# A change to a kernel

A Trainium2 kernel in raw Bass. Each change is traced through the code before it is run; then its result is given, and at the end why.

## The inputs

From the reference program:

~~~python
D_MODEL = 1024
BATCH = 1
SEQ = 128
DEPTH = 1
DEC_BATCH = 1
DEC_SEQ = 512
PAST_LEN = 128
GRID_W = 64
H_ATT = 8
HEAD_DIM = 64
D_ATT = H_ATT * HEAD_DIM
D_HYENA = 512
D_MIX = D_ATT + D_HYENA
D_IN = 3 * D_ATT + 3 * D_HYENA
NA_ROWS = 8
NA_COLS = 16
Q_BLOCK = 128
SHORT_CONV = 3
FILTER_BANDS = 16
EMB_DIM = 1 + 2 * FILTER_BANDS
FILTER_FF = 64
DECAY_TARGET = 1e-2
FAST_DECAY_PCT = 0.3
SLOW_DECAY_PCT = 1.5
MIN_DECAY = math.log(DECAY_TARGET) / SLOW_DECAY_PCT
MAX_DECAY = math.log(DECAY_TARGET) / FAST_DECAY_PCT
N_GROUPS = 4
EXPERTS_PER_GROUP = 4
N_EXPERTS = N_GROUPS * EXPERTS_PER_GROUP
TOP_K = 2
D_EXPERT = 512
N_MOD = 6
EPS = 1e-6
NEG_INF = -1e30
kernel_name = "hybrid_na_hyena_hmoe_diffusion_step"
f32 = jnp.float32
~~~

The reference program's inputs, by name, type and shape:

~~~text
x_prompt: float32 [1, 128, 1024]
x_sample: float32 [1, 512, 1024]
cache_k: float32 [1, 1, 128, 8, 64]
cache_v: float32 [1, 1, 128, 8, 64]
c: float32 [1, 1024]
c_ctx: float32 [1024]
w_ada: float32 [1, 1024, 6144]
b_ada: float32 [1, 6144]
norm1_g: float32 [1, 1024]
w_in: float32 [1, 1024, 3072]
rpb: float32 [1, 8, 15, 31]
conv_w: float32 [1, 3, 1536]
conv_b: float32 [1, 1536]
filt_w1: float32 [1, 33, 64]
filt_b1: float32 [1, 64]
filt_w2: float32 [1, 64, 64]
filt_b2: float32 [1, 64]
filt_w3: float32 [1, 64, 1024]
filt_freq: float32 [1, 64]
hyena_skip: float32 [1, 512]
gnorm_att: float32 [1, 512]
gnorm_hyena: float32 [1, 512]
w_out: float32 [1, 1024, 1024]
norm2_g: float32 [1, 1024]
router_grp_w: float32 [1, 1024, 4]
router_grp_b: float32 [1, 4]
router_exp_w: float32 [1, 1024, 16]
router_exp_b: float32 [1, 16]
w_gate: float32 [1, 16, 1024, 512]
w_up: float32 [1, 16, 1024, 512]
w_down: float32 [1, 16, 512, 1024]
final_g: float32 [1024]
~~~

## The kernel

This version passes the check below. Parts that the changes do not touch are left out, as marked.

~~~python
import math
from contextlib import ExitStack
import numpy as np
import concourse.bass as bass
from concourse import mybir
F32 = mybir.dt.float32
F16 = mybir.dt.float16
F32R = mybir.dt.float32r
I32 = mybir.dt.int32
U32 = mybir.dt.uint32
ALU = mybir.AluOpType
ACT = mybir.ActivationFunctionType
AX = mybir.AxisListType.X
P = 128
D = 1024
KT = D // P
LAT, CTX = 512, 128
TOK = LAT + CTX
NT = TOK // P
CT = NT - 1
H, DH = 8, 64
# ... lines 22 to 27 left out
NE = NG * EPG
# ... lines 29 to 36 left out
CAP = 128
# ... lines 38 to 45 left out
def psum_jobs():
    jobs = []
    turn = [0]
    def add(name, eng, bank=None):
        if bank is None:
            bank = turn[0] % 6
# ... lines 52 to 155 left out
def program(nc, a, outs):
    ctx = ExitStack()
    with ctx:
        def sb(name, shape, dt=F32):
            return ctx.enter_context(nc.sbuf_tensor(name, shape, dt))
        def sem(name):
            return ctx.enter_context(nc.semaphore(name))
        bank = [ctx.enter_context(nc.psum_tensor(f"bank{i}", [P, 512], F32)) for i in range(8)]
# ... lines 164 to 172 left out
        hT = part("hT", 84, [P, KT, TOK], F32)
        hTh, hTl = part("hTh", 64, [P, KT, TOK]), part("hTl", 84, [P, KT, TOK])
        WP = [[part(f"WP{c}{r}", kb, [P, QW]) for r, kb in enumerate(kbs)] for c, kbs in enumerate(WIN_KB)]
        WH = part("WH", 128, [P, HALVES, 4, QW])
        slot_kb = [0, 16, 32, 48, 164, 180]
        slot = [part(f"slot{i}", kb, [P, 4 * QW], F32)[:, :] for i, kb in enumerate(slot_kb)]
        WL = [part(f"WL{i}", kb, [P, 4, QW]) for i, kb in enumerate(slot_kb)]
        big = sb("big", [P, 198 * KB])
        def at(kb, *shape):
            n = int(np.prod(shape))
            v = big[:, int(kb * KB):int(kb * KB) + n]
            if len(shape) == 1:
                return v
            names = "abcd"[:len(shape)]
            return v.rearrange(f"p ({' '.join(names)}) -> p {' '.join(names)}",
                               **{x: s for x, s in zip(names[1:], shape[1:])})
        x = at(64, NT, D)
        s_flt, d_flt = at(104, NT, CH), at(114, NT, CH)
        dec = at(124, NT, CH)
        zf = at(134, TOK)
        mw3 = at(136.5, 2 * CH)
        mh = [at(140.5, TOK), at(143, TOK)]
        KR, KI = at(147, NT, CH), at(157, NT, CH)
        mtmp = [at(167, TOK), at(169.5, TOK)]
        fbuf = at(172, 2, CH)
        xn = at(178, NT, D)
# ... lines 199 to 206 left out
        hyoT = at(104, CB, TOK)
        sq = at(178, CB, TOK)
        t1 = at(140, 2, TOK)
        QT, KTt = at(114.25, CB, TOK), at(124.5, CB, TOK)
# ... lines 211 to 220 left out
        attT = at(186, CB, TOK)
        gt1 = at(84, 2, D)
        G2 = at(92, 2, D)
        SH2 = [at(180, D), at(100, D)]
        wtmp = at(122.25, 2, 2, 512)
        h2 = at(130.5, 2, D)
        h2T = at(138.5, 2, KT, P)
        xg = at(84, 2, D)
        hid = at(104, FE)
        sil = at(106, FE)
# ... lines 231 to 237 stand in the diff
        mrow = [at(151, 2, 512)[0:2], at(108, 2, 512)[0:2]]
        g2row = at(112, 512)[0:2]
        ckT = sb("ckT", [P, CB, P])
        craw = at(176, CH)
        cv = at(196, CH)
        cond = sb("cond", [P, KT, 2])
        scond = sb("scond", [P, KT, 2])
        csig = sb("csig", [P, KT, 2])
        mcol = sb("mcol", [P, 2, KT, 2])
        g1c = sb("g1c", [P, KT])
        cwb = sb("cwb", [P, 3, CB, 4])
        chn = sb("chn", [P, 3, CB])
        mlp_c = sb("mlp_c", [FF, 3])
        mlp_f = sb("mlp_f", [FF, 2])
        w12 = sb("w12", [FF, 2, FF])
        bmask = sb("bmask", [P, NT])
        maskb = sb("maskb", [P, 3, 3 * NA_COLS])
        dftp = sb("dftp", [P, 4, P])
# ... lines 256 to 262 stand in the diff
        rmx = sb("rmx", [P, 4])
        nmx = sb("nmx", [P, 4])
        rsum = sb("rsum", [P, 4])
        rinv = sb("rinv", [P, 4])
# ... lines 267 to 282 stand in the diff
        drained = {"act": sem("act_bank_drained"), "dve": sem("dve_bank_drained")}
        chunk_in = [sem(f"chunk_in{i}") for i in range(NRING)]
        in_mlp, in_dec, in_cond, in_small, in_x, in_base, in_ctx = (
            sem(n) for n in ("in_mlp", "in_dec", "in_cond", "in_small", "in_x", "in_base", "in_ctx"))
# ... lines 287 to 289 left out
        gt1_in, g2_in, sh2_in, tail_in = sem("gt1_in"), sem("g2_in"), sem("sh2_in"), sem("tail_in")
# ... lines 291 to 311 left out
        epsb = sb("epsb", [P, 1])
# ... lines 313 to 316 left out
        gather_go = sem("gather_go")
        sel_ok, idx_full, idx_ok = sem("sel_ok"), sem("idx_full"), sem("idx_ok")
# ... lines 319 to 321 left out
        used = [sem(f"weight_used_{w}") for w in ("gate", "up", "down")]
        xgT_full, xh_ok, xl_ok = sem("xgT_full"), sem("xgT_high_ok"), sem("xgT_low_ok")
        sil_ok, hid_ok = sem("silu_ok"), sem("hid_ok")
# ... lines 325 to 331 stand in the diff
        strip_ok = sem("strip_ok")
        y_cpA, y_cpD = sem("y_copied_act"), sem("y_copied_dve")
        f_cmb, f_rt, f_ok, f_out = sem("f_cmb"), sem("f_rt"), sem("f_ok"), sem("f_out")
        def full(eng, *name):
            eng.wait_ge(pe_full, JOB[name] + 1)
            return bank[JOBS[JOB[name]][1]]
# ... lines 338 to 341 left out
        def wait_past(eng, sema, count):
            if not isinstance(count, int) or count > 0:
                eng.wait_ge(sema, count)
        def win_high(act, c, r):
            i = PROJ[c][1]
            act.wait_ge(chunk_in[i % NRING], 16 * (i // NRING + 1))
            act.copy(WP[c][r][:, :], slot[i % NRING][:, r * QW:(r + 1) * QW]).then_inc(wp_high, 1)
# ... lines 349 to 353 left out
        def expert_steps(eng, p, step):
            for m in range(3):
                step(p, m // 2, m % 2, m)
            with eng.Fori(1, pairs - 2) as i:
                step(p, i, 1)
                step(p, i + 1, 0)
            for m in range(NE - 3, NE + 1):
                step(p, m // 2, m % 2, m)
# ... lines 362 to 370 left out
        def turned_h2(act, b):
            for g in range(2):
# ... lines 373 to 375 left out
                drain(act.copy(h2T[:, b % 2, 4 * g:4 * g + 4, :].rearrange("p a b -> p (a b)"), bk[:, :]), "h2T", b, g)
# ... lines 377 to 385 left out
        pairs = NE // 2
        block = ctx.enter_context(nc.Block())
        @block.sync
        def _(sp):
            sp.dma_start(zf[0:EMB, :], a["zf"]).then_inc(in_mlp, 16)
            sp.dma_start(w12[0:EMB, 0, :], a["w1"]).then_inc(in_mlp, 16)
            sp.dma_start(w12[:, 1, :], a["w2"]).then_inc(in_mlp, 16)
            sp.dma_start(mlp_c[:, :], a["mlp_c"]).then_inc(in_mlp, 16)
            sp.dma_start(mw3[0:FF, :], a["w3"]).then_inc(in_mlp, 16)
            def load_chunk(i):
                if i >= NRING:
                    full(sp, *LAST_JOB[i - NRING])
# ... lines 398 to 400 left out
                sp.dma_start(chunk_view(i), src).then_inc(chunk_in[i % NRING], 16)
            load_chunk(0)
            sp.dma_start(dec, a["dec"].rearrange("(t p) n -> p t n", p=P)).then_inc(in_dec, 16)
            sp.dma_start(bmask[:, :], a["bmask"]).then_inc(in_dec, 16)
            load_chunk(1)
            sp.dma_start(x, a["x"].rearrange("(t p) n -> p t n", p=P)).then_inc(in_x, 16)
            load_chunk(2)
            sp.dma_start(dftp[:, :, :], a["dftp"]).then_inc(in_dft, 16)
            for i in range(3, NCH):
                load_chunk(i)
            full(sp, "V", NT - 1)
            sp.dma_start(x, a["x"].rearrange("(t p) n -> p t n", p=P)).then_inc(in_x, 16)
            wg, wu, wd = a["w_gate"], a["w_up"], a["w_down"]
            def load_expert(e, s, ended=None):
                for j, w in enumerate((wg, wu, wd)):
                    if ended is not None:
                        sp.wait_ge(used[j], ended * 4)
                    src = w[bass.ds(e, 1), :, :] if not isinstance(e, int) else w[e:e + 1, :, :]
                    n = 512 if j < 2 else 1024
                    src = src.rearrange("a (k p) n -> p (a k) n", p=P)
                    sp.dma_start(slot[3 * s + j].rearrange("p (k n) -> p k n", n=n), src)\
                      .then_inc(ew_in[3 * s + j], 16)
            full(sp, *LAST_JOB[-1])
            load_expert(0, 0)
            sp.wait_ge(h2_ok, NT)
            load_expert(1, 1)
            with sp.Fori(1, pairs) as i:
                for s in range(2):
                    load_expert(i * 2 + s, s, i * 2 + (s - 1))
            sp.wait_ge(route_ok, 1)
            v = sp.value_load(over[0:1, 0:1])
            with sp.If(v > 0):
                with sp.Fori(1, NT) as t:
# ... lines 434 to 439 stand in the diff
            sp.wait_ge(f_out, 16 * NT)
            sp.wait_ge(kv_out, 32)
        @block.gpsimd
        def _(pool):
            n_chain = [0]
            def link(ins):
                n_chain[0] += 1
                ins.then_inc(pool_chain, 1)
                pool.wait_ge(pool_chain, n_chain[0])
# ... lines 449 to 452 left out
            link(pool.affine_select(out=tri[:, :], in_=ones[:, :], compare_op=ALU.is_gt, fill=0.0,
                                    base=0, pattern=[[1, P]], channel_multiplier=-1))
            pool.memset(over[:, :], 0).then_inc(consts_ok, 1)
# ... lines 456 to 462 stand in the diff
            for r in range(ROWS):
                pool.dma_start(base[r * NA_COLS:(r + 1) * NA_COLS].rearrange("p h r c -> p h (r c)"),
                               a["rpb"][:, :, (NA_ROWS - 1 - r) * 3 * NA_COLS:(2 * NA_ROWS - 1 - r) * 3 * NA_COLS])\
                    .then_inc(in_base, 16)
            link(pool.memset(Tm, 0.0))
            pool.wait_ge(in_small, 5 * 16)
            pool.wait_ge(in_base, 16 * ROWS)
            def load_modulations():
# ... lines 471 to 474 left out
                for c in range(2):
                    for dst, v, s_in in ((gt1[:, c, :], 2, gt1_in), (G2[:, c, :], 4, g2_in), (SH2[c], 3, sh2_in)):
                        pool.dma_start(dst, m_dram[c:c + 1, v * D:(v + 1) * D].rearrange("a n -> (a n)")
                                       .partition_broadcast(P)).then_inc(s_in, 16)
            for u in range(CT * H):
# ... lines 480 to 483 left out
                kind = 0 if b == 0 else 2 if b == CT - 1 else 1
                for j, t in enumerate(kts):
# ... lines 486 to 488 left out
                    in1 = maskb[:, kind, dt * NA_COLS:(dt + 1) * NA_COLS].unsqueeze(1)\
                        .broadcast_to([P, NA_ROWS, NA_COLS])
# ... lines 491 to 499 left out
            for b in range(NT):
                for n in range(2):
# ... lines 502 to 504 left out
                    link(pool.tensor_tensor(w, w, gt1[:, b // CT, n * 512:(n + 1) * 512], ALU.mult))
# ... lines 506 to 510 left out
            pool.wait_ge(h2_out[0], 16 * 3)
            pool.wait_ge(h2_out[1], 16 * 2)
            def gather(n, s):
                pool.wait_ge(idx_ok, n + 1)
# ... lines 515 to 522 stand in the diff
                                   .partition_broadcast(P)).then_inc(tail_in, 16)
                pool.dma_start(fg, a["fg"].partition_broadcast(P)).then_inc(tail_in, 16)
            def one_pass(p, then=None):
                for s in range(2):
# ... lines 527 to 556 stand in the diff
            def link(ins):
                n_chain[0] += 1
                ins.then_inc(act_chain, 1)
                act.wait_ge(act_chain, n_chain[0])
# ... lines 561 to 572 left out
            for layer in range(2):
                act.wait_ge(sin_arg, layer + 1)
                act.activation(mh[layer][0:FF, :], mtmp[0][0:FF, :], ACT.Sin).then_inc(sin_ok, 1)
                if layer == 0:
                    b = full(act, "ckT")
                    drain(act.copy(ckT[:, :, :].rearrange("p a b -> p (a b)"), b[:, :]), "ckT")
# ... lines 579 to 581 left out
            for t in range(NT):
                link(act.activation(xn[:, t, :], x[:, t, :], ACT.Square, scale=1.0 / 32.0,
                                    accum_out=ss[:, 0, t:t + 1]))
            act.wait_ge(consts_ok, 2)
            act.activation(ss[:, 1, :], ss[:, 0, :], ACT.Sqrt, bias=epsb[:, :]).then_inc(x_rt, 1)
            for kt in range(NT):
                for ri, K in enumerate((KR, KI)):
                    b = full(act, "kf", kt, ri)
                    drain(act.copy(K[:, kt, :], b[:, :]), "kf", kt, ri)
                if kt == 0:
                    act.wait_ge(x_rs, 1)
                act.activation(xn[:, kt, :], x[:, kt, :], ACT.Copy, scale=ss[:, 2, kt:kt + 1]).then_inc(xn_ok, 1)
# ... lines 594 to 596 left out
            for k in range(KT):
                have(act, "xT", k)
                act.copy(hTh[:, k, 0:LAT], hT[:, k, 0:LAT]).then_inc(hTh_ok, 1)
# ... lines 600 to 602 left out
            act.copy(hTh[:, :, LAT:TOK], hT[:, :, LAT:TOK]).then_inc(hTh_ok, 1)
            for c in range(3):
                for cb in range(CB):
# ... lines 606 to 611 left out
                    drain(act.copy(dst, b[:, :].rearrange("p (b r c) -> p b r c", r=ROWS, c=NA_COLS)), "hy", c, cb)
# ... lines 613 to 617 left out
                drain(act.copy(ustrip[:, :, LAT + 2:LAT + 2 + CTX],
                               b[:, :].rearrange("p (a n) -> p a n", n=CTX)), "hyp", c)
                have(act, "hyp", c)
                for cb in range(CB):
# ... lines 622 to 624 left out
                    act.activation(dst, ustrip[:, cb, 1:UW - 2], ACT.Identity, scale=cwb[:, HYROW[c], cb, 1:2],
                                   bias=cwb[:, HYROW[c], cb, 3:4]).then_inc(tap_ok, 1)
            for t in range(NT):
                b = full(act, "zT", t)
                drain(act.copy(zt[:, t, :], b[:, :]), "zT", t)
# ... lines 630 to 652 left out
            for cb in range(CB):
                act.activation(hyoT[:, cb, :], hyoT[:, cb, :], ACT.Copy, scale=chn[:, 1, cb:cb + 1]).then_inc(hg_ok, 1)
            have(act, "invp")
            act.dma_start(cv, a["cv"]).then_inc(in_ctx, 16)
            for ch, dst, scale in (("q", QT, DH ** -0.5), ("k", KTt, 1.0)):
                for cb in range(CB):
                    b = full(act, ch, cb)
                    drain(act.activation(dst[:, cb, 0:LAT], b[:, :], ACT.Copy, scale=scale), ch, cb)
# ... lines 661 to 666 left out
                drain(act.activation(dst[:, :, LAT:TOK], b[:, :].rearrange("p (a n) -> p a n", n=CTX), ACT.Copy,
                                     scale=scale), ch + "p")
            for t in range(NT):
                b = full(act, "V", t)
                drain(act.copy(V[:, t, :], b[:, :]), "V", t)
            b = full(act, "nk")
            drain(act.copy(nkb, b[:, :]), "nk")
            have(act, "nk")
            act.dma_start(outs["v"], V[:, CT, :]).then_inc(kv_out, 16)
# ... lines 676 to 684 left out
            def probs_turned(u):
# ... lines 686 to 689 left out
                drain(act.copy(PT[:, u % 2, 0:nk, :].rearrange("p a b -> p (a b)"), b[:, 0:nk * P]), "pt", u)
# ... lines 691 to 701 left out
            act.activation(ss[:, 6, :], ss[:, 5, :], ACT.Sqrt, scale=1.0 / CH, bias=epsb[:, :]).then_inc(att_rt, 1)
            att_squares(NT - 1)
            have(act, "ast", NT - 1)
            act.activation(ss[:, 4, :], ss[:, 3, :], ACT.Sqrt, scale=1.0 / CH, bias=epsb[:, :]).then_inc(att_rt, 1)
            for b in range(NT + 2):
                if b > 1:
                    turned_h2(act, b - 2)
                if b < NT:
                    act.wait_ge(wt2_ok, 2 * b + 2)
                    link(act.activation(sqd, x[:, b, :], ACT.Square, scale=1.0 / 32.0, accum_out=ss[:, 0, b:b + 1]))
                    act.activation(ss[:, 1, b:b + 1], ss[:, 0, b:b + 1], ACT.Sqrt, bias=epsb[:, :]).then_inc(n_rt, 1)
            act.wait_ge(route_e, 1)
            act.activation(R[:, 1, :, 0:NG], R[:, 0, :, 0:NG], ACT.Exp).then_inc(route_a, 1)
            act.wait_ge(route_e, 2)
            act.activation(R[:, 9, :, 0:1], R[:, 8, :, 0:1], ACT.Exp).then_inc(route_a, 1)
            def high_parts(w, n, s, freed, count):
                act.wait_ge(ew_in[3 * s + w], (n - s) * 8 + 16)
                for r in range(4):
                    if freed is not None:
                        wait_past(act, freed, count + (r + 1))
                    act.copy(WH[:, high_half(w, s), r, :], quarter(s, w, r)).then_inc(high_ok[w], 1)
            def rows_high(n):
                for g in range(2):
                    act.wait_ge(xgT_full, n * 2 + (g + 1))
                    act.copy(xgTh[:, 4 * g:4 * g + 4, :].rearrange("p a b -> p (a b)"), bank[g][:, :]).then_inc(xh_ok, 1)
            def step(p, i, s, m=None):
                n = (i + p * pairs) * 2 + s
                if m == 0:
                    high_parts(1, n, s, None, 0)
                elif m == 1:
                    high_parts(1, n, s, used[0], (n - 1) * 4)
                elif m != NE:
                    high_parts(1, n, s, used[2], (n - 2) * 4)
                if m != NE:
                    act.wait_ge(used[0], n * 4 + 4)
                    wait_past(act, hid_ok, n)
                    act.activation(sil, bank[2][:, :], ACT.Silu).then_inc(sil_ok, 1)
                if m != 0:
                    act.wait_ge(hidT_full, n)
                    act.copy(hidTh[:, :, :].rearrange("p a b -> p (a b)"), bank[4][:, :]).then_inc(hh_ok, 1)
                    if m == NE:
                        high_parts(2, n - 1, 1 - s, used[1], (n - 1) * 4)
                    else:
                        high_parts(2, n - 1, 1 - s, used[0], n * 4)
                if m is None or m + 1 < NE:
                    rows_high(n + 1)
                    high_parts(0, n + 1, 1 - s, used[1], n * 4)
                if m != 0:
# ... lines 750 to 758 stand in the diff
            def one_pass(p):
                wait_past(act, used[2], p * (NE * 4))
                high_parts(0, p * NE, 0, None, 0)
# ... lines 762 to 779 stand in the diff
                    link(act.activation(sqd, x[:, q, :], ACT.Square, scale=1.0 / 32.0, accum_out=ss[:, 0, q:q + 1]))
                    act.activation(ss[:, 1, q:q + 1], ss[:, 0, q:q + 1], ACT.Sqrt, bias=epsb[:, :]).then_inc(f_rt, 1)
        @block.vector
        def _(dve):
            n_chain = [0]
            def link(ins):
                n_chain[0] += 1
                ins.then_inc(dve_chain, 1)
                dve.wait_ge(dve_chain, n_chain[0])
# ... lines 789 to 805 left out
            for layer in range(2):
# ... lines 807 to 809 left out
                for i, (lo, hi) in enumerate(((0, LAT), (LAT, TOK))):
# ... lines 811 to 837 left out
            drain(dve.scalar_tensor_tensor(out=mcol[:, 0], in0=mc[:, 1], scalar=1.0,
                                           in1=g1c[:, :].unsqueeze(2).broadcast_to([P, KT, 2]),
# ... lines 840 to 842 left out
            dve.reciprocal(ss[:, 2, :], ss[:, 1, :]).then_inc(x_rs, 1)
# ... lines 844 to 846 left out
            def input_low(k):
                dve.wait_ge(hTh_ok, k + 1)
                part = (slice(None), k, slice(0, LAT)) if k < KT else (slice(None), slice(None), slice(LAT, TOK))
# ... lines 850 to 931 left out
            drain(dve.tensor_copy(ss[:, 5, :], b[:, 0:NT]), "hst")
            have(dve, "hst")
            dve.tensor_copy(rsh[:, 1, :], ss[:, 5, :]).then_inc(hrt, 1)
            for r in range(4):
                win_low(dve, 5, r)
            def scores(u):
# ... lines 938 to 943 left out
                else:
                    dve.wait_ge(tm_ok, CT * H)
# ... lines 946 to 973 left out
            def stat(b):
                bk = full(dve, "ast", b)
                drain(dve.tensor_copy(ss[:, 3, b:b + 1], bk[:, b:b + 1]), "ast", b)
# ... lines 977 to 990 left out
            link(dve.reciprocal(rsh[:, 1, :], ss[:, 6, :]))
            dve.wait_ge(att_rt, 2)
            link(dve.reciprocal(rsh[:, 0, :], ss[:, 4, :]))
            def modulated(b):
                c = b // CT
                dve.wait_ge(n_rt, b + 1)
                link(dve.reciprocal(ss[:, 2, b:b + 1], ss[:, 1, b:b + 1]))
# ... lines 998 to 1000 left out
                link(dve.scalar_tensor_tensor(out=h2[:, b % 2, :], in0=x[:, b, :], scalar=ss[:, 2, b:b + 1],
# ... lines 1002 to 1006 left out
            dve.wait_ge(in_small, 80)
# ... lines 1008 to 1029 left out
            def r4(i):
                return R[:, i, :, 0:NG]
            def r1(i):
                return R[:, i, :, 0:1]
            def over4(v):
                return v.broadcast_to([P, NT, NG])
            def first_max(val, mx, out, tmp, low):
                link(dve.tensor_reduce(mx, val, AX, ALU.max))
                link(dve.tensor_tensor(out, val, over4(mx), ALU.is_equal))
                link(dve.scalar_tensor_tensor(out=tmp, in0=out, scalar=-float(NG),
                                              in1=iota[:, 0:NG].unsqueeze(1).broadcast_to([P, NT, NG]),
                                              op0=ALU.mult, op1=ALU.add))
                link(dve.tensor_reduce(low, tmp, AX, ALU.min))
# ... lines 1043 to 1047 left out
            prod = R[:, 10].rearrange("p t (g j) -> p t g j", j=EPG)
            link(dve.tensor_tensor(prod, el, r4(3).unsqueeze(3).broadcast_to([P, NT, NG, EPG]), ALU.mult))
            link(dve.tensor_reduce(r4(6), prod.rearrange("p t g j -> p t j g"), AX, ALU.add))
# ... lines 1051 to 1053 left out
            dve.tensor_tensor(r1(8), r1(12), r1(2), ALU.subtract).then_inc(route_e, 1)
            A1, A2, A = R[:, 13], R[:, 14], R[:, 15]
            for dst, j1 in ((A1, 7), (A2, 11)):
                link(dve.tensor_tensor(dst.rearrange("p t (g j) -> p t g j", j=EPG),
# ... lines 1058 to 1063 stand in the diff
            have(dve, "rank")
            link(dve.scalar_tensor_tensor(out=rankm[:, :, :], in0=rk, scalar=1.0, in1=A, op0=ALU.add, op1=ALU.mult))
# ... lines 1066 to 1077 stand in the diff
                    part = slice(4 * g, 4 * g + 4)
                    dve.tensor_tensor(xgTl[:, part, :].rearrange("p a b -> p (a b)"), bank[g][:, :],
                                      xgTh[:, part, :].rearrange("p a b -> p (a b)").bitcast(F32), ALU.subtract)\
                       .then_inc(xl_ok, 1)
# ... lines 1082 to 1086 left out
            def step(p, i, s, m=None):
                n = (i + p * pairs) * 2 + s
                more = m is None or m + 2 < NE
                if more:
                    slots_of(n + 2, i * 2 + (s + 2), s)
                if m != NE:
                    low_parts(1, n, s)
                if m != 0:
                    dve.wait_ge(hh_ok, n)
                    dve.tensor_tensor(hidTl[:, :, :].rearrange("p a b -> p (a b)"), bank[4][:, :],
                                      hidTh[:, :, :].rearrange("p a b -> p (a b)").bitcast(F32), ALU.subtract)\
                       .then_inc(hl_ok, 1)
                    low_parts(2, n - 1, 1 - s)
                if m != NE:
                    dve.wait_ge(used[1], n * 4 + 4)
# ... lines 1102 to 1108 stand in the diff
                    low_parts(0, n + 1, 1 - s)
                if m != 0:
                    dve.wait_ge(used[2], n * 4)
                    wait_past(dve, y_out[1 - s], (n - 1 - (1 - s)) * 8)
                    dve.tensor_copy(yout[:, 1 - s, 512:1024], bank[6][:, :]).then_inc(y_cpD, 1)
            def rest_of_routing():
                dve.wait_ge(route_a, 2)
                link(dve.tensor_reduce(r1(5), r4(1), AX, ALU.add))
                link(dve.reciprocal(r1(5), r1(5)))
                link(dve.tensor_scalar(r1(2), r1(9), 1.0, None, ALU.add))
                link(dve.reciprocal(r1(2), r1(2)))
# ... lines 1120 to 1135 stand in the diff
                dve.wait_ge(consts_ok, 2)
                dve.tensor_scalar(over[0:1, 0:1], R[0:1, 12, 0, 0:1], float(CAP), None, ALU.is_gt).then_inc(route_ok, 1)
            def one_pass(p, then=None):
                for s in range(2):
# ... lines 1140 to 1142 left out
                if then is not None:
# ... lines 1144 to 1146 left out
                expert_steps(dve, p, step)
            one_pass(0, rest_of_routing)
            v = dve.value_load(over[0:1, 0:1])
            with dve.If(v > 0):
                with dve.Fori(1, NT) as p:
                    dve.tensor_scalar(rankm[:, :, :], rankm[:, :, :], -float(CAP), None, ALU.add).then_inc(shifted, 1)
# ... lines 1153 to 1168 stand in the diff
                                             op0=ALU.mult, op1=ALU.mult).then_inc(f_ok, 1)
        @block.tensor
        def _(pe):
            def open_bank(*name):
# ... lines 1173 to 1176 left out
                return bank[JOBS[j][1]]
            def close(ins):
                ins.then_inc(pe_full, 1)
            def group(out, terms, start=True):
                for i, (l, r) in enumerate(terms):
                    ins = pe.matmul(out, l, r, start=(i == 0), stop=(i == len(terms) - 1))
                return ins
# ... lines 1184 to 1190 left out
            def ada(j):
                W = chunk(("ada", j)).rearrange("p (k n) -> p k n", n=512)
                b = open_bank("ada", j)
                close(group(b[0:2, :], [(scond[:, k, :], W[:, k, :]) for k in range(KT)]))
            def col(j):
# ... lines 1196 to 1198 left out
                b = bank[JOBS[JOB[("mcol",)]][1]]
# ... lines 1200 to 1208 left out
            for layer in range(2):
# ... lines 1210 to 1212 left out
                for i, (lo, hi) in enumerate(((0, LAT), (LAT, TOK))):
# ... lines 1214 to 1237 left out
            for kt in range(NT):
                for ri, src in enumerate((s_flt, d_flt)):
                    b = open_bank("kf", kt, ri)
                    if kt < CT:
                        close(group(b[:, :], [(F[:, ri, t, kt * P:(kt + 1) * P], src[:, t, :]) for t in range(CT)]))
# ... lines 1243 to 1334 left out
            def scores(u):
                b, h = u // H, u % H
                hp, pair = h % 2 * DH, h // 2
                bk = open_bank("s", u)
                q = QT[hp:hp + DH, pair, b * P:(b + 1) * P]
                kc = ckT[hp:hp + DH, pair, :] if b < CT else KTt[hp:hp + DH, pair, LAT:TOK]
                ins = pe.matmul(bk[:, 0:P], q, kc, start=True, stop=True)
                kts = key_tiles(b)
                if kts:
                    ins = pe.matmul(bk[:, P:P * (1 + len(kts))], q,
                                    KTt[hp:hp + DH, pair, kts[0] * P:(kts[-1] + 1) * P], start=True, stop=True)
# ... lines 1346 to 1352 left out
            def values(u):
                b, h = u // H, u % H
                cols = slice(h * DH, (h + 1) * DH)
                hp, pair = h % 2 * DH, h // 2
# ... lines 1357 to 1359 left out
                vs = [cv[:, cols]] if b < CT else [V[:, CT, cols]]
                vs += [V[:, t, cols] for t in key_tiles(b)]
                ins = group(bank[6][hp:hp + DH, pair * P:(pair + 1) * P], [(v, PT[:, u % 2, j, :]) for j, v in enumerate(vs)])
# ... lines 1363 to 1383 left out
            def route(b):
# ... lines 1385 to 1392 left out
                close(group(bk[:, 0:NG + NE], [(h2T[:, b % 2, k, :], rw[:, k, :]) for k in range(KT)]))
            pe.wait_ge(in_small, 80)
            for b in range(NT):
                for n in range(2):
                    for job, src, k0 in (("wa", attT, 0), ("wh", hyoT, CB)):
                        bk = open_bank(job, b, n)
                        close(group(bk[:, :], [(src[:, cb, b * P:(b + 1) * P], Ws[n][:, k0 + cb, :])
# ... lines 1400 to 1404 left out
            A = R[:, 15]
# ... lines 1406 to 1408 left out
            for q in range(NT - 1):
                ins = pe.matmul(bk[:, (q + 1) * NE:NT * NE], ones[:, :],
                                A[:, q, :].unsqueeze(1).broadcast_to([P, NT - 1 - q, NE]), start=False, stop=q == NT - 2)
            close(ins)
            bk = open_bank("total")
# ... lines 1414 to 1422 stand in the diff
                for g in range(2):
                    for j in range(4):
                        ins = turn(bank[g][:, j * P:(j + 1) * P], xg[:, s, (4 * g + j) * P:(4 * g + j + 1) * P])
                    ins.then_inc(xgT_full, 1)
            def step(p, i, s, m=None):
                n = (i + p * pairs) * 2 + s
                if m != NE:
                    pe.wait_ge(xl_ok, n * 2 + 2)
                for w, freed in ((0, sil_ok), (1, hid_ok)):
                    if m == NE:
                        break
                    wait_past(pe, freed, n)
                    for r in range(4):
                        pe.wait_ge(low_ok[w], n * 4 + (r + 1))
                        for k in range(2):
                            cols = slice(k * FE, (k + 1) * FE)
                            ins = products(bank[2 + w][:, :], (xgTh[:, 2 * r + k, :], xgTl[:, 2 * r + k, :]),
                                           (WH[:, high_half(w, s), r, cols], WL[3 * s + w][:, r, cols]),
                                           r == 0 and k == 0, r == 3 and k == 1)
                        ins.then_inc(used[w], 1)
                    if w == 0 and m != 0:
                        turn_hidden(n)
                if m == NE:
                    turn_hidden(n)
                if m is None or m + 2 < NE:
                    numbers(n + 2, s)
                if m is None or m + 1 < NE:
                    turn_rows(n + 1, 1 - s)
                if m != 0:
                    pe.wait_ge(hl_ok, n)
                    wait_past(pe, y_cpA, n - 1)
                    wait_past(pe, y_cpD, n - 1)
                    for f in range(FE // P):
                        pe.wait_ge(low_ok[2], (n - 1) * 4 + (f + 1))
                        for half in range(2):
                            cols = slice(half * 512, (half + 1) * 512)
                            ins = products(bank[5 + half][:, :], (hidTh[:, f, :], hidTl[:, f, :]),
                                           (WH[:, high_half(2, 1 - s), f, cols], WL[3 * (1 - s) + 2][:, f, cols]),
                                           f == 0, f == 3)
                        ins.then_inc(used[2], 1)
            def turn_hidden(n):
                pe.wait_ge(hid_ok, n)
                wait_past(pe, hl_ok, n - 1)
                for f in range(FE // P):
                    ins = turn(bank[4][:, f * P:(f + 1) * P], hid[:, f * P:(f + 1) * P])
                ins.then_inc(hidT_full, 1)
            def one_pass(p):
# ... lines 1470 to 1473 left out
                expert_steps(pe, p, step)
# ... lines 1475 to 1477 left out
            with pe.If(v > 0):
                with pe.Fori(1, NT) as p:
                    one_pass(p)
def constants():
    f = np.float32
    feats, decs = [], []
    lo, hi = math.log(1e-2) / 1.5, math.log(1e-2) / 0.3
    deltas = np.abs(np.linspace(lo, hi, CH))
    fb = np.linspace(1e-4, 15, 16)[:, None]
    for L in (LAT, CTX):
        t = np.linspace(0.0, 1.0, L)[None, :]
        w = 2.0 * np.pi * np.arange(L)[None, :] / L
        feats.append(np.concatenate([t, np.cos(fb * w), -np.sin(fb * w)], axis=0))
        decs.append(np.exp(-t.T * deltas[None, :]))
    bmask = np.ones((P, NT))
    bmask[0, 0] = bmask[0, CT] = 0.0
    def transforms(L):
        n, k = np.arange(L)[:, None], np.arange(L)[None, :]
        th = np.pi * ((2 * k + 1) * n % (4 * L)) / (2 * L) * 1.0
        th = 2 * np.pi * ((2 * k + 1) * n % (4 * L)) / (4 * L)
        return np.cos(th), -np.sin(th)
# ... lines 1499 to 1501 left out
    dft = np.stack([np.stack([tiles(c), tiles(s)], 1).reshape(P, -1),
                    np.stack([tiles(c.T / LAT), tiles(s.T / LAT)], 1).reshape(P, -1)])
    c, s = transforms(CTX)
    dftp = np.stack([c, s, c.T / CTX, s.T / CTX], 1)
    maskb = np.full((P, 3, 3 * NA_COLS), -1e30)
    for kind, b in enumerate((0, 1, LAT // P - 1)):
        for p in range(P):
            qc = b * NA_COLS + p % NA_COLS
            cs = min(max(qc - NA_COLS // 2, 0), GRID_W - NA_COLS)
            kc = (b - 1) * NA_COLS + np.arange(3 * NA_COLS)
            maskb[p, kind, (kc >= cs) & (kc < cs + NA_COLS)] = 0.0
    return {
# ... lines 1514 to 1520 stand in the diff
    from concourse.bass_utils import run_bass_kernel_spmd
    g = {k: np.asarray(v) for k, v in inp.items()}
    def cols(v):
        return v.reshape(-1, P).T
    latent = g["x_sample"][0].reshape(ROWS, CT, NA_COLS, D).transpose(1, 0, 2, 3).reshape(LAT, D)
    taps = np.stack([*g["conv_w"][0], g["conv_b"][0]], 0)
    padded = np.pad(g["rpb"][0], ((0, 0), (0, 0), (NA_COLS, NA_COLS)))
    shifted = np.stack([padded[:, :, NA_COLS - 1 - c:4 * NA_COLS - 1 - c] for c in range(NA_COLS)], 0)
    arrays = {
        "x": np.concatenate([latent, g["x_prompt"][0]], 0),
        "cond": np.stack([cols(g["c"][0]), cols(g["c_ctx"])], 2),
        "ck": g["cache_k"][0, 0].reshape(CTX, CH), "cv": g["cache_v"][0, 0].reshape(CTX, CH),
        "w_ada": g["w_ada"][0], "b2": np.broadcast_to(g["b_ada"], (2, 6 * D)), "w_in": g["w_in"][0],
        "w_out": g["w_out"][0], "w_gate": g["w_gate"][0], "w_up": g["w_up"][0], "w_down": g["w_down"][0],
        "g1c": cols(g["norm1_g"][0]), "g2r": np.broadcast_to(g["norm2_g"], (2, D)), "fg": g["final_g"],
        "cwb": np.stack([taps[:, (c - WX0) * CH:(c - WX0 + 1) * CH].reshape(4, CB, P).transpose(2, 1, 0) for c in HY], 1),
        "chn": np.stack([cols(g["hyena_skip"][0]), cols(g["gnorm_hyena"][0]), cols(g["gnorm_att"][0])], 1),
        "w1": g["filt_w1"][0], "w2": g["filt_w2"][0], "w3": g["filt_w3"][0],
        "mlp_c": np.stack([g["filt_b1"][0], g["filt_b2"][0], g["filt_freq"][0]], 1),
        "rw": np.concatenate([g["router_grp_w"][0], g["router_exp_w"][0]], 1),
        "rb": np.concatenate([g["router_grp_b"][0], g["router_exp_b"][0]], 0),
# ... lines 1542 to 1546 left out
    for name, v in arrays.items():
        v = np.ascontiguousarray(v)
        sent["in_" + name] = v
        a[name] = nc.dram_tensor("in_" + name, v.shape, mybir.dt.from_np(v.dtype), kind="ExternalInput").ap()
    shapes = {"y": (TOK, D), "k": (CTX, CH), "v": (CTX, CH)}
    outs = {n: nc.dram_tensor("out_" + n, s, F32, kind="ExternalOutput").ap() for n, s in shapes.items()}
    program(nc, a, outs)
    r = run_bass_kernel_spmd(nc, [sent], core_ids=[0]).results[0]
    y = r["out_y"]
    ys = y[:LAT].reshape(CT, ROWS, NA_COLS, D).transpose(1, 0, 2, 3).reshape(1, LAT, D)
    kv = (1, 1, CTX, H, DH)
    return y[LAT:].reshape(1, CTX, D), ys, r["out_k"].reshape(kv), r["out_v"].reshape(kv)
~~~

## The check

Each version is built for the chip and then run in the instruction-level simulator with its race detector on. The run must end, and the outputs must be finite and agree with the reference within bounds. A version can fail by a data race, a semaphore race, a deadlock, NaN or inf, wrong values, a read of memory that it has not written, or a refusal by the build. The simulator fills memory that was never written with NaN and refuses most reads of bytes that still belong to an earlier tile. The race detector takes semaphore waits and drains, with what follows from them, as order. Queue order serves between TensorE's matmuls and transposes, except in the row-tile case below; on another engine it does not order a compute instruction's write after an earlier compute instruction's read, whatever the distance. It also counts as data races, when nothing orders them, two engines on one PSUM bank and 32-partition quadrant, reads included; two matmuls from different row tiles of one tiling mode into one bank and quadrant; and two Pool instructions in which different Q7 cores both read or both write the same 16 partitions, the cores being counted from each operand's start partition. A wait on an engine's compute instruction covers its earlier compute instructions. Most reads of SBUF or PSUM bytes last written under another tensor's name are refused, padding included.

## Change 1, to the kernel above

~~~diff
--- before.py
+++ after.py
@@ -231,7 +231,7 @@
         yout = at(108, 2, D)
         gt2 = at(116, 2, D)
         fg = at(124, D)
-        ya, yb = at(0, NT, D), at(20, NT, D)
+        yab = at(0, NT, 2, D)
         sqd = at(147, D)
         ident = sb("ident", [P, P])
         b_buf = [at(147, 2, 512)[0:2], at(104, 2, 512)[0:2]]
@@ -256,7 +256,9 @@
         ones = sb("ones", [P, P])
         tri = sb("tri", [P, P])
         iota = sb("iota", [P, P], F16)
-        tid = sb("tid", [P, NT], F16)
+        tid = sb("tid", [P, 2, NT], F16)
+        dest = sb("dest", [P, NT, NE], F16)
+        pair = sb("pair", [P, 2, NT, 2], F16)
         rw = sb("rw", [P, KT, NG + NE])
         rb = sb("rb", [P, NG + NE])
         ss = sb("ss", [P, 8, NT])
@@ -267,16 +269,15 @@
         lg = sb("lg", [P, NT, NG + NE])
         R = at(151, 16, NT, NE)
         rankm = sb("rankm", [P, NT, NE])
-        posf = sb("posf", [P, 2, NT])
-        posi = sb("posi", [P, 2, NT], I32)
         wts = sb("wts", [P, 2, NT])
         over = sb("over", [1, 1], I32)
         rsh = sb("rsh", [P, 2, NT])
         sel = at(160, 2, NT, P // 2).bitcast(F16)
-        idx = sb("idx", [P, 2], I32)
+        idx = sb("idx", [P, 2, 2], I32)
+        sidx = sb("sidx", [P, 2], I32)
         m_dram = nc.dram_tensor("m_scratch", [2, 6 * D], F32).ap()
         h2_dram = nc.dram_tensor("h2_scratch", [TOK, D], F32).ap()
-        y_dram = nc.dram_tensor("y_scratch", [NT * NE * P, D], F32).ap()
+        y_dram = nc.dram_tensor("y_scratch", [1 + 2 * TOK, D], F32).ap()
         hTh_ok, hTl_ok = sem("hT_high_ok"), sem("hT_low_ok")
         wp_high, wp_low = sem("w_in_high_ok"), sem("w_in_low_ok")
         pe_full = sem("pe_bank_full")
@@ -325,7 +326,7 @@
         hidT_full, hh_ok, hl_ok = sem("hidT_full"), sem("hidT_high_ok"), sem("hidT_low_ok")
         y_out = [sem("y_out0"), sem("y_out1")]
         yab_in = [sem(f"results_in{t}") for t in range(NT)]
-        f_a, f_b, f_c = sem("first_weighted"), sem("results_summed"), sem("gated")
+        f_a, sidx_ok, dest_ok = sem("first_weighted"), sem("scatter_idx_ok"), sem("dest_ok")
         g2row_in, pn_ok = sem("g2row_in"), sem("probs_normed")
         osq_ok, osum_ok, hsum_ok = sem("osq_ok"), sem("osum_ok"), sem("hsum_ok")
         stores_ok = sem("stores_ok")
@@ -434,6 +435,10 @@
                     with sp.Fori(0, pairs) as i:
                         for s in range(2):
                             load_expert(i * 2 + s, s, (t * pairs + i) * 2 + (s - 1))
+            sp.wait_ge(stores_ok, 1)
+            table = y_dram[1:1 + 2 * TOK, :].rearrange("(k t p) n -> p t k n", k=2, p=P)
+            for t in range(NT):
+                sp.dma_start(yab[:, t], table[:, t]).then_inc(yab_in[t], 16)
             for t in range(NT):
                 sp.wait_ge(f_ok, t + 1)
                 sp.dma_start(outs["y"][t * P:(t + 1) * P, :], x[:, t, :]).then_inc(f_out, 16)
@@ -456,7 +461,7 @@
             pool.dma_start(rw[:, :, :], a["rw"].rearrange("(k p) n -> p k n", p=P)).then_inc(in_small, 16)
             pool.dma_start(rb[:, :], a["rb"].partition_broadcast(P)).then_inc(in_small, 16)
             pool.dma_start(iota[:, :], a["iota"]).then_inc(in_small, 16)
-            pool.dma_start(tid[:, :], a["tid"]).then_inc(in_small, 16)
+            pool.dma_start(tid[:, :, :], a["tid"]).then_inc(in_small, 16)
             pool.dma_start(maskb[:, :, :], a["maskb"]).then_inc(in_small, 16)
             have(pool, "invp")
             have(pool, "hst")
@@ -515,8 +520,15 @@
                 wait_past(pool, xgT_full, n * 2 - 2)
                 pool.sem_inc(gather_go, 1)
                 pool.indirect_dma_start(out=xg[:, s, :], out_offset=None, in_=h2_dram,
-                                        in_offset=bass.IndirectOffsetOnAxis(ap=idx[:, s:s + 1].bitcast(U32), axis=0))\
+                                        in_offset=bass.IndirectOffsetOnAxis(ap=idx[:, s, 0:1].bitcast(U32), axis=0))\
                     .then_inc(xg_in[s], 16)
+            def scatter(n, s):
+                pool.wait_ge(sidx_ok, n + 1)
+                pool.wait_ge(y_cpA, n + 1)
+                pool.wait_ge(y_cpD, n + 1)
+                pool.sem_inc(gather_go, 1)
+                pool.indirect_dma_start(out=y_dram, out_offset=bass.IndirectOffsetOnAxis(ap=sidx[:, s:s + 1].bitcast(U32), axis=0),
+                                        in_=yout[:, s, :], in_offset=None).then_inc(y_out[s], 16)
             def load_tail():
                 for c in range(2):
                     pool.dma_start(gt2[:, c, :], m_dram[c:c + 1, 5 * D:6 * D].rearrange("a n -> (a n)")
@@ -527,30 +539,22 @@
                     gather(p * NE + s, s)
                 if then is not None:
                     then()
-                with pool.Fori(0, pairs - 1) as i:
-                    for s in range(2):
-                        gather((i + p * pairs) * 2 + (s + 2), s)
+                expert_steps(pool, p, step)
+                for s in range(2):
+                    pool.wait_ge(y_out[s], (p + 1) * (pairs * 16))
+            def step(p, i, s, m=None):
+                n = (i + p * pairs) * 2 + s
+                if m is None or m + 2 < NE:
+                    gather(n + 2, s)
+                if m != 0:
+                    scatter(n - 1, 1 - s)
             one_pass(0, load_tail)
             pool.wait_ge(route_ok, 1)
             v = pool.value_load(over[0:1, 0:1])
             with pool.If(v > 0):
                 with pool.Fori(1, NT) as p:
                     one_pass(p)
-            pool.wait_ge(stores_ok, 1)
-            def results(table):
-                for t in range(NT):
-                    for k, buf in enumerate((ya, yb)):
-                        pool.indirect_dma_start(out=buf[:, t, :], out_offset=None, in_=table,
-                                                in_offset=bass.IndirectOffsetOnAxis(ap=posi[:, k, t:t + 1].bitcast(U32), axis=0))\
-                            .then_inc(yab_in[t], 16)
-            with pool.If(v > 0):
-                results(y_dram)
-            with pool.Else():
-                results(y_dram[0:NE * P, :])
-            pool.wait_ge(tail_in, 48)
-            for t in range(NT):
-                pool.wait_ge(f_b, t + 1)
-                pool.tensor_tensor(yb[:, t, :], yb[:, t, :], gt2[:, t // CT, :], ALU.mult).then_inc(f_c, 1)
+            pool.sem_inc(stores_ok, 1)
         @block.scalar
         def _(act):
             n_chain = [0]
@@ -750,9 +754,6 @@
                     act.wait_ge(used[2], n * 4)
                     wait_past(act, y_out[1 - s], (n - 1 - (1 - s)) * 8)
                     act.copy(yout[:, 1 - s, 0:512], bank[5][:, :]).then_inc(y_cpA, 1)
-                    act.wait_ge(y_cpA, n)
-                    act.wait_ge(y_cpD, n)
-                    act.dma_start(y_dram[bass.ds((n - 1) * P, P), :], yout[:, 1 - s, :]).then_inc(y_out[1 - s], 16)
             full(act, "rt", NT - 1)
             act.wait_ge(h2_out[0], 16 * 3)
             act.wait_ge(h2_out[1], 16 * 2)
@@ -762,18 +763,15 @@
                 rows_high(p * NE)
                 act.wait_ge(route_ok, 1)
                 expert_steps(act, p, step)
-                for s in range(2):
-                    act.wait_ge(y_out[s], (p + 1) * (pairs * 16))
             one_pass(0)
             v = act.value_load(over[0:1, 0:1])
             with act.If(v > 0):
                 with act.Fori(1, NT) as p:
                     one_pass(p)
-            act.copy(ss[:, 7, :], ss[:, 6, :]).then_inc(stores_ok, 1)
             for t in range(NT + 1):
                 if t < NT:
-                    act.wait_ge(yab_in[t], 32)
-                    act.activation(ya[:, t, :], ya[:, t, :], ACT.Copy, scale=wts[:, 0, t:t + 1]).then_inc(f_a, 1)
+                    act.wait_ge(yab_in[t], 16)
+                    act.activation(yab[:, t, 0], yab[:, t, 0], ACT.Copy, scale=wts[:, 0, t:t + 1]).then_inc(f_a, 1)
                 if t > 0:
                     q = t - 1
                     act.wait_ge(f_cmb, t)
@@ -1058,6 +1056,10 @@
                                        r4(3).unsqueeze(3).broadcast_to([P, NT, NG, EPG]),
                                        r4(j1).unsqueeze(2).broadcast_to([P, NT, NG, EPG]), ALU.mult))
             dve.tensor_tensor(A, A1, A2, ALU.add).then_inc(assigned, 1)
+            for s in range(2):
+                link(dve.tensor_copy(pair[:, s, :, 0], tid[:, 0, :]))
+            link(dve.scalar_tensor_tensor(out=dest[:, :, :], in0=A2, scalar=float(TOK),
+                                          in1=tid[:, 1, :].unsqueeze(2).broadcast_to([P, NT, NE]), op0=ALU.mult, op1=ALU.add))
             bk = full(dve, "rank")
             rk = R[:, 10]
             drain(dve.tensor_copy(rk, bk[:, 0:NT * NE].rearrange("p (t e) -> p t e", e=NE)), "rank")
@@ -1066,12 +1068,17 @@
             link(dve.tensor_scalar(rankm[:, :, :], rankm[:, :, :], -1.0, None, ALU.add))
             def slots_of(n, e, s):
                 wait_past(dve, idx_full, n - 1)
+                dve.tensor_copy(pair[:, s, :, 1:2], dest[:, :, bass.ds(e, 1)]).then_inc(dest_ok, 1)
                 dve.tensor_tensor(sel[:, s], iota[:, :].unsqueeze(1).broadcast_to([P, NT, P]),
                                   rankm[:, :, bass.ds(e, 1)].broadcast_to([P, NT, P]), ALU.is_equal).then_inc(sel_ok, 1)
             def numbers(n, s):
                 dve.wait_ge(idx_full, n + 1)
                 wait_past(dve, xg_in[s], (n - s) * 8)
-                dve.tensor_copy(idx[:, s:s + 1], bank[7][:, 0:1]).then_inc(idx_ok, 1)
+                dve.tensor_copy(idx[:, s, :], bank[7][:, 0:2]).then_inc(idx_ok, 1)
+            def keep_rows(n, s):
+                dve.wait_ge(idx_ok, n + 1)
+                wait_past(dve, y_out[s], (n - s) * 8)
+                dve.tensor_copy(sidx[:, s:s + 1], idx[:, s, 1:2]).then_inc(sidx_ok, 1)
             def rows_low(n):
                 for g in range(2):
                     dve.wait_ge(xh_ok, n * 2 + (g + 1))
@@ -1102,7 +1109,10 @@
                     dve.wait_ge(sil_ok, n + 1)
                     wait_past(dve, hidT_full, n)
                     dve.tensor_tensor(hid, sil, bank[3][:, :], ALU.mult).then_inc(hid_ok, 1)
+                if m != NE:
+                    keep_rows(n, s)
                 if more:
+                    dve.wait_ge(sidx_ok, n + 1)
                     numbers(n + 2, s)
                 if m is None or m + 1 < NE:
                     rows_low(n + 1)
@@ -1120,16 +1130,6 @@
                 w1 = wts[:, 0, :].unsqueeze(2)
                 link(dve.tensor_tensor(w1, r1(2), r1(5), ALU.mult))
                 link(dve.tensor_tensor(wts[:, 1, :].unsqueeze(2), w1, r1(9), ALU.mult))
-                row, more = R[:, 9], R[:, 11]
-                link(dve.scalar_tensor_tensor(out=row, in0=iota[:, 0:NE].unsqueeze(1).broadcast_to([P, NT, NE]),
-                                              scalar=float(P), in1=rk, op0=ALU.mult, op1=ALU.add))
-                for p in range(1, NT):
-                    link(dve.tensor_scalar(more, rk, float(p * CAP), float(NE * P - CAP), ALU.is_ge, ALU.mult))
-                    link(dve.tensor_tensor(row, row, more, ALU.add))
-                for k, Ak in enumerate((A1, A2)):
-                    link(dve.tensor_tensor(Ak, Ak, row, ALU.mult))
-                    link(dve.tensor_reduce(posf[:, k, :].unsqueeze(2), Ak, AX, ALU.add))
-                link(dve.tensor_copy(posi[:, :, :], posf[:, :, :]))
                 bk = full(dve, "total")
                 drain(dve.tensor_reduce(R[:, 12, 0, 0:1], bk[:, 0:NE], AX, ALU.max), "total")
                 have(dve, "total")
@@ -1153,16 +1153,16 @@
                     dve.wait_ge(shifted, p)
                     one_pass(p)
             dve.wait_ge(tail_in, 48)
-            for t in range(NT + 2):
+            for t in range(NT + 1):
                 if t < NT:
                     dve.wait_ge(f_a, t + 1)
-                    dve.scalar_tensor_tensor(out=yb[:, t, :], in0=yb[:, t, :], scalar=wts[:, 1, t:t + 1], in1=ya[:, t, :],
-                                             op0=ALU.mult, op1=ALU.add).then_inc(f_b, 1)
-                if 0 < t <= NT:
-                    dve.wait_ge(f_c, t)
-                    dve.tensor_tensor(x[:, t - 1, :], x[:, t - 1, :], yb[:, t - 1, :], ALU.add).then_inc(f_cmb, 1)
-                if t > 1:
-                    q = t - 2
+                    first, second = yab[:, t, 0], yab[:, t, 1]
+                    link(dve.scalar_tensor_tensor(out=second, in0=second, scalar=wts[:, 1, t:t + 1], in1=first,
+                                                  op0=ALU.mult, op1=ALU.add))
+                    link(dve.tensor_tensor(second, second, gt2[:, t // CT, :], ALU.mult))
+                    dve.tensor_tensor(x[:, t, :], x[:, t, :], second, ALU.add).then_inc(f_cmb, 1)
+                if t > 0:
+                    q = t - 1
                     dve.wait_ge(f_rt, q + 1)
                     link(dve.reciprocal(ss[:, 2, q:q + 1], ss[:, 1, q:q + 1]))
                     dve.scalar_tensor_tensor(out=x[:, q, :], in0=x[:, q, :], scalar=ss[:, 2, q:q + 1], in1=fg,
@@ -1414,9 +1414,10 @@
             close(group(bk[:, 0:NE], [(ones[:, :], A[:, t, :]) for t in range(NT)]))
             have(pe, "rank")
             def numbers(n, s):
+                pe.wait_ge(dest_ok, n + 1)
                 pe.wait_ge(sel_ok, n + 1)
                 wait_past(pe, idx_ok, n)
-                group(bank[7][:, 0:1], [(sel[:, s, t, :], tid[:, t:t + 1]) for t in range(NT)]).then_inc(idx_full, 1)
+                group(bank[7][:, 0:2], [(sel[:, s, t, :], pair[:, s, t, :]) for t in range(NT)]).then_inc(idx_full, 1)
             def turn_rows(n, s):
                 pe.wait_ge(xg_in[s], (n - s) * 8 + 16)
                 wait_past(pe, xl_ok, n * 2)
@@ -1514,7 +1515,7 @@
         "zf": np.concatenate(feats, 1).astype(f), "dec": np.concatenate(decs, 0).astype(f),
         "bmask": bmask.astype(f), "dft": dft.astype(f), "dftp": dftp.astype(f), "maskb": maskb.astype(f),
         "iota": np.tile(np.arange(P, dtype=np.float16), (P, 1)),
-        "tid": (np.arange(NT)[None, :] * P + np.arange(P)[:, None]).astype(np.float16),
+        "tid": (np.arange(NT)[None, None, :] * P + np.arange(P)[:, None, None] + np.arange(2)[None, :, None]).astype(np.float16),
     }
 def kernel(**inp):
     import concourse.bacc as bacc
~~~

### Trace

1. Hunks in order.
 - `ya`, `yb` become `yab = at(0, NT, 2, D)`, 40 KB at offset 0.
 - `tid` becomes [P,2,NT]; `dest` and `pair` are new fp16 tensors.
 - `posf`, `posi` go; `idx` becomes [P,2,2]; `sidx` is new; `y_dram` shrinks to `1 + 2 * TOK` = 1281 rows.
 - Semaphores `f_b`, `f_c` go; `sidx_ok`, `dest_ok` come.
 - SP loads `yab[:, t]` from `table` after `stores_ok`.
 - Pool loads the wider `tid`, gathers from `idx[:, s, 0:1]`, gains `scatter` and `step`, loses the result gathers and the `gt2` multiply, and raises `stores_ok`.
 - ACT loses the `y_dram` DMA, its end-of-pass `y_out` waits and its `stores_ok` copy; it waits for `yab_in` 16.
 - DVE builds `pair` and `dest`, gains `keep_rows`, loses the position arithmetic, and takes over Pool's `gt2` multiply in the tail.
 - PE `numbers` waits for `dest_ok` and writes `bank[7][:, 0:2]`.
 - The host array `tid` gains a plane of token + 1.

2. Values. `tid[p,0,t]` is 128t+p and plane 1 is one more. `dest` = 640·A2 + token + 1, so first choices land in rows 1..640 and second choices in 641..1280. All these integers are below 2048 and exact in fp16. An unassigned entry has `rankm` −1 and matches no `iota` value. A filled slot gives (token, row); an empty slot gives (0, 0), a gather of token 0 and a scatter to row 0. Row 0 is a dump that `y_dram[1:1 + 2 * TOK]` never reads. The maximum index 1280 is in bounds.

3. Are all rows read by SP written? Each token has one A1 and one A2 expert, and every rank below 128 is served in pass 0, the rest in the conditional passes. `"(k t p) n -> p t k n"` puts choice k of token tile t at `yab[:, t, k]`, shape [128,2,1024] on both sides. No unwritten row is read.

4. `pair` and `dest`. The column 0 copies and `dest` are linked on DVE after A2's linked product. `in_small` 80 covers all five loads, `tid` included. `slots_of(n)` waits `idx_full` ≥ n−1, so PE's `numbers(n-2)` has finished reading slot s. PE waits `dest_ok` n+1 for the RAW, and a wait on an engine's compute instruction covers its earlier compute instructions, so column 0 is covered. The [P,NT,1] shapes match. In `scores` and `values`, `hp, pair = ...` is local to those functions; left-out bodies cannot be judged.

5. `idx` reuse. DVE step n does `keep_rows(n)`: waits `idx_ok` n+1, then writes `sidx`, then `dve.wait_ge(sidx_ok, n + 1)` before `numbers(n+2)` overwrites the same `idx` slot. The gather's read is covered by `wait_past(dve, xg_in[s], (n - s) * 8)`. Steps 14 and 15 have no such wait, but a next pass begins after `dve.wait_ge(shifted, p)`, which covers earlier DVE instructions. This closes.

6. `sidx` reuse. For n=2, `keep_rows` waits `y_out[0]` ≥ 16, which is scatter(0); n=3 waits `y_out[1]` ≥ 16; n=15 waits `y_out[1]` ≥ 112, seven scatters of slot 1. The indices are free before being overwritten. One scatter per semaphore is in flight, because ACT's and DVE's `yout` copies wait for the former one in that slot, so no partial count meets a wait.

7. Deadlock? Pool step 1: gather(3) needs `idx_ok` 4 from DVE step 1, which precedes DVE's `y_cpD`. Then scatter(0) needs `y_cpA`, `y_cpD` of 1 from step 1. DVE step 2 needs scatter(0), which waits on nothing in step 2. Middle, step 8: `keep_rows(8)` needs scatter(6), issued in Pool step 7 on the copies of step 7. Last, step 16: no gather, scatter(15) only. The final waits are 8·16 = 128 per slot. Nothing cycles.

8. `stores_ok`. Pool raises it after both `y_out` reach their totals; those scatters follow `y_cpA` n+1, whose copy follows `used[2]`. So the weights in slots at 0, 16 and 32 KB are all consumed before SP writes `yab`. The expert weights' ACT and DVE readers precede the matmuls. The DRAM read also follows every scatter.

9. Tail. DVE iteration t waits `f_a` t+1, links two operations on `second`, adds to x, raises `f_cmb`; then for q=t−1 waits `f_rt` t. ACT iteration t raises `f_a` before waiting `f_cmb` t. At t=0, t=2 and t=5 each side finds its value. `tail_in` 48 covers `gt2` and `fg`. ACT's read of `wts` follows `route_ok`. No user of `f_b` or `f_c` is printed. Space growth is small.

10. Scatter against scatter: can two write row 0 unordered? The Trainium skill (DMA: Bandwidth & Descriptors) says two DMAs through the same engine or queue are not ordered and only the completion semaphore orders them. Sixteen experts share 1280 assignments, 80 on average, so padding slots, and so row 0, are expected in most scatters. Scatter(n) waits `y_cpD` n+1, raised in DVE step n+1. That step first runs `keep_rows(n+1)`, waiting `y_out[1-s]` ≥ (n+1−(1−s))·8, which includes scatter(n−1). For n=1: step 2 waits `y_out[0]` ≥ 16, so scatter(0) is done. For n=7: step 8 waits `y_out[0]` ≥ 64, scatter(6) done. These neighbours are ordered.

11. The last trip differs: `if m != NE: keep_rows(n, s)`. In step 16 DVE has no `keep_rows`; before `y_cpD` it waits only `y_out[1]` ≥ (15−1)·8 = 112, scatter(13). ACT's wait is the same. `sidx_ok` 16 comes from `keep_rows(15)`, also `y_out[1]` 112. Scatter(14) raises `y_out[0]` from 112 to 128, and the first wait for 128 is Pool's end-of-pass wait, after scatter(15) has been issued. So scatter(14) and scatter(15) are both open, and both write row 0 when experts 14 and 15 have free slots. A detector that takes an indirect destination as the whole table sees the overlap in any case.

12. Duplicates of row 0 inside one scatter: the same skill page asks for unique indices and says that a repeated row keeps one writer's data, which here leaves the numbers alone, since row 0 is never read and the empty slots of one expert all carry token 0's result. Numbers are therefore right.

13. Weighing: values, counts and tail hold. The one access not closed is the write of `y_dram` row 0 by scatter(15) against scatter(14), with only same-queue issue order between them. Whether the detector follows an indirect destination is not shown and leaves real room for a pass. By the printed rules the forecast is a data race, narrowly.

Verdict before the run: it fails with a data race (chance of passing: 49 in 100).

### Result

The version failed with a data race.

~~~text
RaceCondition: Single-core race (core 0)
WRITE(y_scratch) without proper synchronization with prior op WRITE(y_scratch) that updates y_out0 to 128, but this WRITE only waited on y_out0 >= 112. Both are SDMA packets (numbered per (queue, engine) ring, over the whole run, in the order their producers registered them): prior is packets on SWDGE queue 0 (qPoolDynamic) engines 8,9,10,11,12,13,14,15 (#57 on engine 0); current is packets on SWDGE queue 0 (qPoolDynamic) engines 8,9,10,11,12,13,14,15 (#58 on engine 0): the two DMAs spray these bytes over their engines differently (or the simulator does not know which engine moves which byte o [cut]
Prior Instruction I-558 :  PL DMACopy out=[dt.float32@y_scratch_set:[[1024, 1281], [1, 1024]]] in=[dt.float32@big_set+27648:[[50688, 128], [1, 1024]], dt.uint32@sidx_set:[[2, 128], [1, 1]], R[Pool_last_index_556]] queue=qPoolDynamic mode=Copy oob_is_err=True cce_op=AluOpType.bypass single_packet=False ant_dge_precooked=False  update:S[y_out0]+=16
Current Instruction I-565 :  PL DMACopy out=[dt.float32@y_scratch_set:[[1024, 1281], [1, 1024]]] in=[dt.float32@big_set+28672:[[50688, 128], [1, 1024]], dt.uint32@sidx_set+1:[[2, 128], [1, 1]], R[Pool_last_index_563]] queue=qPoolDynamic mode=Copy oob_is_err=True cce_op=AluOpType.bypass single_packet=False ant_dge_precooked=False  update:S[y_out1]+=16
~~~

## Trying a fix

Step 11 found it: the prior op raising `y_out0` to 128 is scatter(14), I-558; the current one, I-565 on `y_out1`, is scatter(15), covered only by 112. Both write `y_scratch`. Each scatter must itself wait for its predecessor in the other slot.

~~~diff
--- before.py
+++ after.py
@@ -525,4 +525,5 @@
             def scatter(n, s):
                 pool.wait_ge(sidx_ok, n + 1)
+                wait_past(pool, y_out[1 - s], (n + s) * 8)
                 pool.wait_ge(y_cpA, n + 1)
                 pool.wait_ge(y_cpD, n + 1)
~~~

For scatter(15), `(n + s) * 8` is 128 on `y_out[0]`, so scatter(14) has landed; scatter(14) itself asks for 112 on `y_out[1]`, scatter(13). Scatter(0) asks for nothing. Each awaited scatter was issued earlier by Pool, so no cycle arises, and the next increment of that semaphore is issued after the wait. The same count holds across passes. The remaining risk is a fault in the tail, which the failing run never reached. Chance of passing: 86 in 100.

The patched version passed the check.

The passing run confirms that the added wait orders the last two scatters; the patched version was not run on a chip. It cures the fault. "Each scatter must itself wait" is too strong: earlier neighbours were already ordered through `keep_rows`, and a wait for scatter(14) on `y_out[0]`, placed in Pool's last step alone before scatter(15), would also order the pair. Given up is the overlap of the last two scatters.

## Why change 1 failed

The deciding rule, that a completion semaphore and not a shared queue orders two DMAs, comes from the Trainium skill's page on DMA. Before the change ACT stored each expert's results to rows of its own, from `(n - 1) * P`, so no two stores met.

On a chip the old race is harmless: the code reads only rows from 1, and row 0 receives discarded values.

The trace in hindsight. The forecast was right. Step 11 decided it: there is no `keep_rows` in step 16, so nothing before scatter(15) waits for scatter(14). Step 10's ordered neighbours recount correctly: 16 for n=1, 64 for n=7.

The doubt in step 13, whether the detector follows an indirect destination, is settled: it does. Whether it takes the whole table or the rows indexed, which step 11 left open, these runs do not show. Step 10's statement that most scatters have empty slots rested on an average of 80 per expert. The doubt about the tail in the forecast of the try is settled by the passing run. The conditional later passes have no printed run evidence.

To carry over. When two DMAs may write the same bytes, as indirect scatters do whose padding slots share a dump row, look for a completion wait that orders the one after the other, directly or through other engines. Look above all at a peeled last step, where a helper that supplied that wait is skipped. That the shared row is never read does not excuse the pair in the race check.
